# A change to a kernel

A Trainium2 kernel in raw Bass. Each change is traced through the code before it is run; then its result is given, and at the end why.

## The inputs

From the reference program:

~~~python
D_MODEL = 1024
BATCH = 1
SEQ = 512
DEPTH = 1
HEAD_DIM = 64
N_FOX_HEADS = 8
N_SB_HEADS = 8
FOX_WIDTH = N_FOX_HEADS * HEAD_DIM
SB_WIDTH = N_SB_HEADS * HEAD_DIM
MIX_WIDTH = FOX_WIDTH + SB_WIDTH
IN_COLS = 3 * FOX_WIDTH + 3 * SB_WIDTH + N_FOX_HEADS
Q_BLOCK = 128
N_MEM = 256
N_MEM_HEADS = 4
MEM_HEAD_DIM = D_MODEL // N_MEM_HEADS
D_FF = ((8 * D_MODEL // 3 + 255) // 256) * 256
CONV_WIDTH = 3
EPS = 1e-6
DEPTH_2 = 2
CHUNK = 64
N_A = DEPTH_2 // 2
N_B = DEPTH_2 - N_A
GMLP_BLOCK = 128
GATE_DIM = 2 * D_MODEL
A_GROUPS = 8
A_GROUP_DIM = GATE_DIM // A_GROUPS
B_HEADS = 8
QK_NOPE = 128
QK_ROPE = 64
V_HEAD = 128
Q_LORA = 384
KV_LORA = 256
ROPE_THETA = 10000.0
D_FF_2 = 4 * D_MODEL
_drawn_inputs = setup_inputs
def setup_inputs(seed=0):
    out = dict(first_inputs(seed))
    for name, value in second_inputs(seed + 1).items():
        if name != "x":
            out[name + "_2"] = value
    return out
def setup_inputs(seed=0):
    import zlib
    import numpy as np
    out = dict(_drawn_inputs(seed))
    spreads = {}
    factors = {'fox_out_g': 4.748,
     'sb_out_g': 4.637,
     'xattn_norm_g': 8.0,
     'mem_norm_g': 8.0,
     'ffn_norm_g': 4.35,
     'conv_b': 4.477,
     'a_ln_v_g_2': 4.817,
     'a_ln_v_b_2': 8.0,
     'b_q_norm_g_2': 8.0,
     'kv_src_norm_g_2': 4.44,
     'kv_a_norm_g_2': 3.653}
    for name, (base, spread) in spreads.items():
        noise = np.random.default_rng([zlib.crc32(name.encode()), seed]).standard_normal(out[name].shape)
        drawn = base * np.exp(spread * noise) if base else spread * noise
        out[name] = __import__('jax').numpy.asarray(drawn.astype(out[name].dtype))
    for name, factor in factors.items():
        out[name] = (out[name] * factor).astype(out[name].dtype)
    return out
~~~

## The kernel

This version passes the check below. Parts that the changes do not touch are left out, as marked.

~~~python
from contextlib import ExitStack
import numpy as np
import concourse.bass as bass
from concourse import mybir
F32 = mybir.dt.float32
F32R = mybir.dt.float32r
I32 = mybir.dt.int32
ALU = mybir.AluOpType
ACT = mybir.ActivationFunctionType
AX = mybir.AxisListType
P = 128
S = 512
D = 1024
KT = D // P
TT = S // P
NMEM = 256
# ... lines 17 to 20 left out
D_FF = 2816
# ... lines 22 to 24 left out
NOPE, ROPE, VH = 128, 64, 128
# ... lines 26 to 30 left out
SLOT = 2048
COLS = 256
# ... lines 33 to 38 stand in the diff
    [("conv_w2", 44), ("conv_b", 44), ("final_norm_g", 8), ("mix0", 8), ("mix1", 8), ("mlp0", 8), ("mlp1", 8)],
    [("a_ln_v_g_2", 16), ("a_ln_v_b_2", 16), ("b_q_norm_g_2", 3), ("kv_src_norm_g_2", 8),
# ... lines 41 to 49 left out
class Count:
    def __init__(self):
        self.n = 0
def weight_stream(w):
    def columns(name, first, n=COLS, tiles=2):
# ... lines 55 to 63 left out
    def quarter(name, granule, half, tiles=4):
# ... lines 65 to 92 left out
    down = lambda name, n: [quarter(name, n, half) for half in range(2)]
    out = tokens("w_in", 0) + [columns("w_in", 6 * HEADS * HD, n=HEADS, tiles=1)]
    out += [columns("w_in", HEADS * HD, tiles=3), columns("w_in", HEADS * HD + COLS, tiles=6), ("tiles", 2)]
    out += tokens("w_in", 2) + mkv(0, 1, 2, 3) + tokens("w_in", 5) + w_in(3) + w_in(4)
# ... lines 97 to 103 stand in the diff
    for n in range(4):
        out += [("tiles", 2)] * (n == 3) + tokens("a_w_in_2", GATE // 512 + n)
    out += [("tiles", 2)]
    out += gate_u[0:7] + [("tiles", 4)] + gate_u[7:8]
# ... lines 108 to 120 stand in the diff
                                    / np.float32(ROPE))).astype(np.float32), 4).reshape(P, 1), name="inv_freq")
    with ExitStack() as ctx:
        def sb(name, shape, dt=F32):
            return ctx.enter_context(nc.sbuf_tensor(name, shape, dt))
        def sem(name):
            return ctx.enter_context(nc.semaphore(name))
        raw = sb("raw", [P, 2, SLOT])
        w_hi = sb("w_hi", [P, 2, SLOT], F32R)
        w_lo = sb("w_lo", [P, 2, SLOT], F32R)
# ... lines 130 to 132 left out
        g_hi = sb("g_hi", [P, 4, S], F32R)
        g_lo = sb("g_lo", [P, 4, S], F32R)
# ... lines 135 to 142 left out
        def at(start, *shape):
            n = int(np.prod(shape))
            v = arena[:, start:start + n]
            if len(shape) == 2:
                return v.rearrange("p (a b) -> p a b", b=shape[1])
            return v
# ... lines 149 to 163 left out
        t_buf, r_buf, t_four = at(19456, 2, S), at(20480, 2, S), at(19456, 4, S)
        stick = at(20480, S + 1)
# ... lines 166 to 172 stand in the diff
        diag, diag_kv = at(19456, 2, S), at(4096, S)
        mla_q, mla_k, mla_v, mla_qr = at(0, 8, S), at(4096, 8, S), at(8192, TT, 1024), at(12288, 4, S)
# ... lines 175 to 181 left out
        last_g, last_s = at(0, 4, S), at(2048, 4, S)
        sums = {name: at(4096 + 1024 * j, 2, S) for j, name in enumerate(("P3", "P4", "P5", "P6", "P7"))}
        turned_first, turned_last = at(9216, 2, S), at(10240, 2, S)
        quarters, second_form, final_gain = at(11264, 2, SLOT), at(15360, 1024), at(16384, 8, P)
# ... lines 186 to 196 left out
        bank = [ctx.enter_context(nc.psum_tensor(f"bank{i}", [P, S], F32)) for i in range(8)]
        tile_bank, s_bank, pt_bank, o_bank = bank[0:4], bank[4:6], bank[6], bank[7]
# ... lines 199 to 227 left out
        w_loaded = [sem("w_loaded0"), sem("w_loaded1")]
        w_hi_done = sem("w_hi_done")
        w_split = sem("w_split")
        w_split_pool = sem("w_split_pool")
        tile_full = sem("tile_full")
        tile_taken = sem("tile_taken")
# ... lines 234 to 240 left out
        std_done = sem("std_done")
# ... lines 242 to 246 left out
        act_out = sem("act_out")
        t_made = sem("t_made")
# ... lines 249 to 255 left out
        o_taken = sem("o_taken")
# ... lines 257 to 269 left out
        y_std = sem("y_std")
# ... lines 271 to 276 stand in the diff
        out_vector = sem("out_vector")
        out_scalar = sem("out_scalar")
        stored = sem("stored")
        def cols_view(t, slot):
            return t[:, slot, :].rearrange("p (k n) -> p k n", n=COLS)
        def rows_view(t, slot):
            return t[:, slot, :].rearrange("p (k n) -> p k n", k=2)
        def quarter_view(t, slot):
            return t[:, slot, :].rearrange("p (k n) -> p k n", k=4)
        def gain(name, i=0):
            c = COLUMN[name] + i
            return vec[:, c:c + 1]
# ... lines 289 to 325 left out
        def keys(kind, i):
# ... lines 327 to 342 stand in the diff
                CHUNKS.append(item)
                ENDS.append(passed)
        START.append(passed)
        MLP_AT = (NOT_SHARED, len(CHUNKS))
# ... lines 347 to 355 stand in the diff
            size, _, _, used = CHUNKS[c]
            at = slice(j * size // PIECES, (j + 1) * size // PIECES)
            views = [t[:, slot_of(c), at] for t in (w_hi, w_hi if c == GATE_CHUNK else w_lo, raw)]
# ... lines 359 to 368 left out
        LAST = GRANULES - 1
        PRODUCTS = ("P1", "P2", "P6", "P4", "P7", "P5", "P3")
        FORM_OF = {"P1": "B11", "P2": "B21", "P6": "T2", "P4": "T4", "P7": "T3", "P5": "T1", "P3": "B22"}
# ... lines 372 to 375 left out
        KEPT = {"P1": (s_bank[0], s_bank[1]), "P2": (pt_bank, o_bank)}
        def jobs_of(m, n):
            return TURN_JOBS[2 * n - 2:2 * n] if m == 1 and 1 <= n <= 4 else []
        class Blocks:
# ... lines 380 to 394 left out
            def step(self, kind, n, tiles, pieces):
                self.first_tile[kind, n] = START[self.m] + self.tiles
                self.tiles += tiles
                self.kept += kind in KEPT
                for j in range(pieces):
                    self.piece_at[kind, n, j] = len(self.used_by)
                    self.place.append((len(self.used_by) + self.skipped) % 4)
                    self.used_by.append((kept_full, self.kept) if kind in KEPT else (tile_full, START[self.m] + self.tiles))
            def lows(self, kind, n, j=0):
                return by_vector(MLP_AT[self.m]) + self.piece_at[kind, n, j] + 1
            def up_slot(self, c):
                return (MLP_AT[self.m] + c + self.m) % 2
            def up_loads(self, c):
                slot = self.up_slot(c)
                before = loads[slot] if self.m else loads_before[slot]
                return before + 16 * (c // 2 + 1)
            def source(self, kind, n, j=0):
                if kind == "up":
                    return raw[:, self.up_slot(n), 1024 * j:1024 * j + 1024]
                if kind == "down":
                    return quarters[:, n, 1024 * j:1024 * j + 1024]
                return {"B11": b11, "B21": b21, "B22": b22, "T1": first_form[self.m], "T2": second_form, "T3": b12,
                        "T4": fourth_form[self.m]}[FORM_OF[kind]]
            def ring(self, t, kind, n, j=0):
                at = self.place[self.piece_at[kind, n, j]]
                return t[:, at // 2, 1024 * (at % 2):1024 * (at % 2) + 1024]
            def wait_place(self, engine, p):
                before = [q for q in range(p) if self.place[q] == self.place[p]]
                if before:
                    done, value = self.used_by[before[-1]]
                    engine.wait_ge(done, value)
# ... lines 426 to 432 stand in the diff
        MLP = [Blocks(m) for m in range(2)]
        assert [b.tiles for b in MLP] == [MLP_TILES, MLP_TILES + 8] and len(MLP[0].used_by) == MLP_PIECES
        by_half = [[x[:, 4 * half:4 * half + 4, 256 * t:256 * t + 256] for half in range(2)] for t in range(2)]
        b11, b21, b12, b22 = [quarters[:, j // 2, 1024 * (j % 2):1024 * (j % 2) + 1024] for j in range(4)]
        a11, a21 = [last_g[:, 0:2, 256 * t:256 * t + 256] for t in range(2)]
        a12, a22 = [last_g[:, 2:4, 256 * t:256 * t + 256] for t in range(2)]
        s1, s2, s3, s4 = [last_s[:, j, :].rearrange("p (k n) -> p k n", k=2) for j in range(4)]
        block = ctx.enter_context(nc.Block())
        @block.sync
        def _(sp):
            x_cols = x_in.rearrange("(t p) n -> p t n", p=P)
            first_rows = w["w_in"].rearrange("(k p) n -> p k n", p=P)
            for k in range(2):
                sp.dma_start(x_stage[:, :, P * k:P * k + P], x_cols[:, :, P * k:P * k + P]).then_inc(x_first[k], 16)
                sp.dma_start(quarter_view(raw, 0)[:, k:k + 1, :], first_rows[:, k:k + 1, 0:512]).then_inc(w_first[k], 16)
# ... lines 448 to 452 left out
            def load_mlp(m):
                b = MLP[m]
                up_cols = w[f"w1_{m}"].rearrange("(k p) n -> p k n", p=P)
                down_rows = w[f"w2_{m}"].rearrange("(k p) n -> p k n", p=P)
                def load_up(c):
                    slot = b.up_slot(c)
                    sp.dma_start(cols_view(raw, slot), up_cols[:, :, COLS * c:COLS * c + COLS]).then_inc(w_loaded[slot], 16)
                def load_quarter(n, half):
                    sp.dma_start(quarter_view(quarters, half), down_rows[:, 4 * n:4 * n + 4, 512 * half:512 * half + 512])\
                      .then_inc(quarter_loaded[half], 16)
# ... lines 463 to 470 left out
                sp.wait_ge(w_split, b.lows("up", 0, 1))
                load_up(2)
                for n in range(LAST):
                    for c in (2 * n + 3, 2 * n + 4):
                        if c < 2 * GRANULES:
                            sp.wait_ge(w_split, b.lows("up", c - 2, 1))
                            load_up(c)
                    sp.wait_ge(w_split, b.lows("P2", n))
                    sp.wait_ge(form_made, 28 * m + 4 * n + 3)
                    load_quarter(n + 1, 0)
                    sp.wait_ge(w_split, b.lows("P3", n))
                    load_quarter(n + 1, 1)
            def wait_split(c):
# ... lines 484 to 498 stand in the diff
                for dst, src in parts(raw[:, slot, :]):
                    sp.dma_start(dst, src).then_inc(w_loaded[slot], 16)
            load_mlp(1)
            out_tiles = out.rearrange("(t p) n -> p t n", p=P)
            def store(t, half, block, made, n):
                sp.wait_ge(made, n)
                sp.dma_start(out_tiles[:, t, 512 * half:512 * half + 512], block[:, t % 2, :]).then_inc(stored, 16)
# ... lines 506 to 511 left out
            sp.wait_ge(stored, 16 * 8)
# ... lines 513 to 620 left out
        def _(pe):
# ... lines 622 to 627 left out
            def next_bank():
                if tile.n >= 4:
                    pe.wait_ge(tile_taken, tile.n - 3)
                return tile_bank[tile.n % 4]
            def full(last):
                last.then_inc(tile_full, 1)
                tile.n += 1
            def split_sum(dst, stationary, moving, arrive=None, part=None):
                n = len(stationary)
                for k in part or range(n):
                    (a_hi, a_lo), (b_hi, b_lo) = stationary[k], moving[k]
                    if arrive is not None:
                        pe.wait_ge(h_ready, arrive + k + 1)
                    nc.tensor.matmul(dst, a_hi, b_hi, start=(k == 0), stop=False)
                    nc.tensor.matmul(dst, a_hi, b_lo, start=False, stop=False)
                    last = nc.tensor.matmul(dst, a_lo, b_hi, start=False, stop=(k == n - 1))
                return last
            def h_tiles(n=KT, first=0, cut=slice(0, S)):
                return [(h_hi[:, first + k, cut], h_lo[:, first + k, cut]) for k in range(n)]
# ... lines 647 to 1016 left out
            back(3)
# ... lines 1018 to 1033 stand in the diff
                                                ones[:, 0:1], start=True, stop=True)
                last.then_inc(stat_full, 2)
# ... lines 1036 to 1236 left out
        def _(dve):
# ... lines 1238 to 1240 left out
            def keep_order(ins):
                ins.then_inc(own, 1)
                mine.n += 1
            def settle():
                dve.wait_ge(own, mine.n)
            low_n = Count()
            def split_low(pieces=PIECES):
                for _ in range(pieces):
                    if low_n.n < PIECES * len(CHUNKS):
                        c, j = low_n.n // PIECES, low_n.n % PIECES
                        low_n.n += 1
                        if j == 0 or not SHARED[c]:
                            hi, lo, src = split_piece(c, j)
                            dve.wait_ge(w_hi_done, highs(c) + j + 1)
                            V.tensor_tensor(lo, src, hi.bitcast(F32), ALU.subtract).then_inc(w_split, 1)
            def take(fn):
                dve.wait_ge(tile_full, tile.n + 1)
                b = tile_bank[tile.n % 4]
                fn(b).then_inc(tile_taken, 1)
                tile.n += 1
# ... lines 1261 to 1277 left out
            def sum_squares(s, n_tiles):
# ... lines 1279 to 1281 left out
                while n > 1:
                    m = n // 2
                    ins = V.tensor_tensor(s[:, 0:m, :], s[:, 0:m, :], s[:, n - m:n, :], ALU.add)
# ... lines 1285 to 1567 left out
            taps = Count()
            def w_col(name, pair, j):
                return gain(name, 2 * pair + (j % 2) + 22 * (j // 2))
            def take_first_up():
                def first_up(j):
                    take(lambda b: V.tensor_tensor(conv_u[:, j, 2:], b[:], rstd[:, 0, :], ALU.mult))
# ... lines 1574 to 1586 stand in the diff
                                           ALU.mult, ALU.mult).then_inc(tap_made, 1)
                    taps.n += 1
            def first_taps():
                for j in range(4):
                    acts.n += 1
                    dve.wait_ge(act_out, acts.n)
                    keep_order(V.scalar_tensor_tensor(conv_y[:, j, :], conv_u[:, j, 1:S + 1], w_col("conv_w1", 0, j),
                                                      conv_y[:, j, :], ALU.mult, ALU.add))
                for j in range(4):
                    dve.wait_ge(own, mine.n - 3 + j)
# ... lines 1597 to 1615 stand in the diff
                else:
                    dve.wait_ge(t_made, made.n)
                lows_done()
# ... lines 1619 to 1626 stand in the diff
                    if pair < 10:
                        lo_g(pair, j, t_buf[:, j, :])
                    else:
                        low_half(h_lo[:, 6 + j, :], h_hi[:, 6 + j, :], t_buf[:, j, :], None, h_ready)
# ... lines 1631 to 1645 stand in the diff
            sum_squares(sq, KT)
            sum_squares(sq_normed, KT)
# ... lines 1648 to 1651 left out
            V.tensor_tensor(both, both, of_x, ALU.mult).then_inc(t_made, 1)
# ... lines 1653 to 1816 left out
                    take(lambda b: V.scalar_tensor_tensor(sums["P4"][:, j, :], b[:], -1.0, sums["P4"][:, j, :],
                                                          ALU.mult, ALU.add))
                elif t < 2:
                    take(lambda b: V.tensor_tensor(sums["P3"][:, j, :], b[:], sums["P3"][:, j, :], ALU.add))
# ... lines 1821 to 2059 left out
        def _(act):
            A = nc.scalar.activation
            tile, hi_n, made, stats, acts, unit = (Count() for _ in range(6))
# ... lines 2063 to 2067 left out
            def split_high(pieces=PIECES):
                for _ in range(pieces):
                    if high_n.n < PIECES * len(CHUNKS):
                        c, j = high_n.n // PIECES, high_n.n % PIECES
# ... lines 2072 to 2077 stand in the diff
                                act.wait_ge(tile_full, MLP[0].first_tile["down", c - NOT_SHARED] + 4)
                            elif c >= 2:
                                act.wait_ge(tile_full, ENDS[c - 2])
                        A(hi, src, ACT.Copy).then_inc(w_hi_done, 1)
# ... lines 2082 to 2084 left out
            def taken(n=1):
                tile.n += n
                act.wait_ge(tile_taken, tile.n)
            def squares(s, n, src):
                A(s[:, n, :], src, ACT.Square).then_inc(sq_done, 1)
            def high_half(dst, src, scale=1.0):
                A(dst, src, ACT.Copy, scale=scale).then_inc(hi_done, 1)
# ... lines 2092 to 2129 left out
            def hi_g(granule, from_t=True):
                for j in range(2):
                    if from_t:
                        made.n += 1
                        act.wait_ge(t_made, made.n)
                    high_half(g_hi[:, 2 * (granule % 2) + j, :], t_buf[:, j, :])
# ... lines 2136 to 2283 left out
            def mem_split(g):
                if g % 2:
                    act.wait_ge(o_taken, start_group + g + 1)
                    if g // 2 >= 2:
                        act.wait_ge(tile_full, start_tile + 8 * (g // 2 - 1))
# ... lines 2289 to 2294 left out
            def high_of_scaled():
                for n in range(KT):
                    act.wait_ge(tap_made, n + 1)
                    if n < KT - 1:
                        act.wait_ge(h_passed, n + 1)
# ... lines 2300 to 2343 stand in the diff
                high_half(h_hi[:, 6 + j, :], t_buf[:, j, :])
            down()
# ... lines 2346 to 2348 left out
            for n in range(KT):
                A(sq_normed[:, n, :], x[:, n, :], ACT.Square, scale=gain("final_norm_g", n)).then_inc(sq_done, 1)
            root(None, rstd_col[:, 0:4], None, col_bank[:, 0:4], D)
            made.n += 1
            act.wait_ge(t_made, made.n)
# ... lines 2354 to 2422 left out
                act.wait_ge(tile_taken, b.first_tile["up", 2 * n + j // 2] + j % 2 + 1)
# ... lines 2424 to 2468 left out
                tile.n = b.first_tile["down", 0]
# ... lines 2470 to 2616 left out
~~~

## The check

Each version is built for the chip and then run in the instruction-level simulator with its race detector on. The run must end, and the outputs must be finite and agree with the reference within bounds. A version can fail by a data race, a semaphore race, a deadlock, NaN or inf, wrong values, a read of memory that it has not written, or a refusal by the build. The simulator fills memory that was never written with NaN and refuses most reads of bytes that still belong to an earlier tile.

## Change 1, to the kernel above

~~~diff
--- before.py
+++ after.py
@@ -33,6 +33,8 @@
 PIECES = 2
 GATE_CHUNK = 2
 MLP_TILES, MLP_PIECES = 110, 85
+GATE_GRANULES = 4
+GATE_TILES, GATE_PIECES = 18 * GATE_GRANULES, 15 * GATE_GRANULES
 VECTORS = [
     [("attn_norm_g", 8), ("fox_out_g", 4), ("sb_out_g", 4), ("xattn_norm_g", 8), ("mem_norm_g", 8),
      ("ffn_norm_g", 8), ("conv_w0", 44), ("conv_w1", 44)],
@@ -97,7 +99,9 @@
     out += [quarter("w_mkv", g, half, tiles=1) for half in (2, 3) for g in range(2)] + down("w_out", 0) + down("w_out", 1)
     out += [columns("w_mq", COLS * c) for c in range(4)] + [rows("w_mo", c) for c in range(4)]
     out += [g(0), v(0)]
-    for n in range(5):
+    before_gate = sum(item[0] not in ("tiles", "gate", "mlp1") for item in out)
+    out += [("gate", GATE_TILES)]
+    for n in range(GATE_GRANULES, 5):
         out += [g(2 * n + 1), v(2 * n + 1), g(2 * n + 2), v(2 * n + 2)] + down("w_down", n)
     out += [rows("w_down", 10)]
     gate_u = [columns("a_w_in_2", COLS * c) for c in range(8)]
@@ -108,13 +112,13 @@
     for n in range(4):
         first, second = down("a_w_out_2", n)
         out += [first, ("tiles", 4 if n < 3 else 0), second]
-    not_shared = sum(item[0] not in ("tiles", "mlp1") for item in out)
+    not_shared = sum(item[0] not in ("tiles", "gate", "mlp1") for item in out)
     out += [("mlp1", MLP_TILES)]
     out += [columns("b_w_q_a_2", 0), columns("b_w_q_a_2", 256, n=128, tiles=1)]
     out += [columns("kv_w_a_2", 0), (SLOT, 1, k_rope, P)]
     out += [q_heads(p) for p in range(4)] + [kv_heads(c) for c in range(2)]
     out += [rows("b_w_o_2", c) for c in range(4)]
-    return out, not_shared
+    return out, not_shared, before_gate
 def build(nc, w, out):
     x_in, mem_in = w["x"], w["mem"]
     freq = nc.inline_tensor(np.tile((np.float32(10000.0) ** (-np.arange(0, ROPE, 2, dtype=np.float32)
@@ -166,7 +170,9 @@
         f_z, f_a = at(12800, S), at(13312, S)
         mix_rs = row_stats[:, 0:4]
         conv_u, conv_y, conv_s = at(4096, 4, S + 2), at(6656, 4, S), at(8704, 2, S)
-        h_scaled = at(9728, KT, S)
+        h_scaled = at(0, KT, S)
+        gate_sums = {"P5": at(18432, 2, S), "P6": at(9728, 2, S), "P7": at(20480, 2, S)}
+        gate_forms = {"T1": at(16384, 1024), "T2": at(15360, 1024), "T4": at(17408, 1024)}
         gm_v, gm_u = at(0, TT, GATE), at(8192, 16, S)
         bs_all, ws_t, ws_sum, ws_stage = at(16384, 8, P), at(17408, 8, P), at(18432, 8, P), at(8192, 8, P)
         lat_q, lat_kv, lat_sq, rope_q = at(0, 3, S), at(6656, 2, S), at(4096, 5, S), at(4608, 2, S)
@@ -271,6 +277,13 @@
         y_inv = sem("y_inv")
         y_gained = sem("y_gained")
         h_passed = sem("h_passed")
+        gate_quarter = [sem("gate_quarter0"), sem("gate_quarter1")]
+        gate_form = sem("gate_form")
+        gate_left_made = sem("gate_left_made")
+        gate_left_hi = sem("gate_left_hi")
+        gate_left = sem("gate_left")
+        gate_kept = sem("gate_kept")
+        gate_folded = sem("gate_folded")
         tap_made = sem("tap_made")
         rope_copied = sem("rope_copied")
         rope_used = sem("rope_used")
@@ -327,16 +340,19 @@
             return NMEM if kind == "mem" else P * (i + 1)
         CHUNKS, ENDS, LOADS, START = [], [], [], []
         passed, loads = 0, [0, 0]
-        stream, NOT_SHARED = weight_stream(w)
+        stream, NOT_SHARED, GATE_AT = weight_stream(w)
         def slot_of(c):
             return (c + (c >= NOT_SHARED)) % 2
         for item in stream:
+            if item[0] == "gate":
+                GATE_START, gate_loads_before = passed, loads
+                loads = [n + 16 * 2 * GATE_GRANULES for n in loads]
             if item[0] == "mlp1":
                 START.append(passed)
                 loads_before = loads
                 loads = [n + 16 * 8 for n in loads]
             passed += item[1]
-            if item[0] not in ("tiles", "mlp1"):
+            if item[0] not in ("tiles", "gate", "mlp1"):
                 slot = slot_of(len(CHUNKS))
                 loads[slot] += 16 * (len(CHUNKS) > 0) * len(item[2](raw[:, 0, :]))
                 LOADS.append(loads[slot])
@@ -347,9 +363,9 @@
         MLA_OUT = range(NOT_SHARED + 10, NOT_SHARED + 14)
         SHARED = [c >= NOT_SHARED and c not in MLA_OUT for c in range(len(CHUNKS))]
         def highs(c):
-            return PIECES * c + MLP_PIECES * (c >= NOT_SHARED)
+            return PIECES * c + GATE_PIECES * (c >= GATE_AT) + MLP_PIECES * (c >= NOT_SHARED)
         def by_vector(chunks):
-            return PIECES * chunks - sum(SHARED[:chunks]) + MLP_PIECES * (chunks > NOT_SHARED)
+            return PIECES * chunks - sum(SHARED[:chunks]) + GATE_PIECES * (chunks > GATE_AT) + MLP_PIECES * (chunks > NOT_SHARED)
         def by_pool(chunks):
             return sum(SHARED[:chunks])
         def split_piece(c, j):
@@ -426,7 +442,45 @@
                 else:
                     c = MLP_AT[self.m] - 2
                     engine.wait_ge(tile_full, ENDS[c if slot_of(c) == self.place[p] // 2 else c + 1])
-        highs_before = [PIECES * MLP_AT[0], PIECES * MLP_AT[1] + MLP_PIECES]
+        highs_before = [GATE_PIECES + PIECES * MLP_AT[0], GATE_PIECES + PIECES * MLP_AT[1] + MLP_PIECES]
+        class GateBlocks:
+            def __init__(self):
+                self.tiles, self.kept = 0, 0
+                self.first_tile, self.piece_at, self.used_by, self.place = {}, {}, [], []
+                for n in range(GATE_GRANULES):
+                    for c in range(4 * n, 4 * n + 4):
+                        self.step("up", c, 2, 2)
+                    for name in PRODUCTS:
+                        self.step(name, n, 0 if name in KEPT else 2, 1)
+            def step(self, kind, n, tiles, pieces):
+                self.first_tile[kind, n] = GATE_START + self.tiles
+                self.tiles += tiles
+                self.kept += kind in KEPT
+                for j in range(pieces):
+                    self.piece_at[kind, n, j] = len(self.used_by)
+                    self.place.append((len(self.used_by) + 2 * slot_of(GATE_AT)) % 4)
+                    self.used_by.append((gate_kept, self.kept) if kind in KEPT else (tile_full, GATE_START + self.tiles))
+            def lows(self, kind, n, j=0):
+                return by_vector(GATE_AT) + self.piece_at[kind, n, j] + 1
+            def highs(self, kind, n, j=0):
+                return PIECES * GATE_AT + self.piece_at[kind, n, j] + 1
+            def up_slot(self, c):
+                return slot_of(GATE_AT + c)
+            def source(self, kind, n, j=0):
+                if kind == "up":
+                    return raw[:, self.up_slot(n), 1024 * j:1024 * j + 1024]
+                return {"B11": b11, "B21": b21, "B22": b22, "T3": b12, **gate_forms}[FORM_OF[kind]]
+            def ring(self, t, kind, n, j=0):
+                at = self.place[self.piece_at[kind, n, j]]
+                return t[:, at // 2, 1024 * (at % 2):1024 * (at % 2) + 1024]
+            def wait_place(self, engine, p):
+                if p >= 4:
+                    engine.wait_ge(*self.used_by[p - 4])
+                else:
+                    engine.wait_ge(tile_full, ENDS[GATE_AT - 2 + p // 2])
+        GATE_W = GateBlocks()
+        assert GATE_W.tiles == GATE_TILES and len(GATE_W.used_by) == GATE_PIECES and GATE_PIECES % 4 == 0
+        GATE_LEFTS = {"P1": 1, "P7": 2, "P2": 3, "P4": 3, "P6": 4, "P5": 5, "P3": 6}
         def left_form(t, product):
             tiles, first = LEFT_OF[product]
             return t[:, tiles, first:first + 256]
@@ -484,15 +538,45 @@
                 sp.wait_ge(w_split, by_vector(c + 1))
                 if SHARED[c]:
                     sp.wait_ge(w_split_pool, by_pool(c + 1))
+            def load_gate():
+                up_cols = w["w_up"].rearrange("(k p) n -> p k n", p=P)
+                down_rows = w["w_down"].rearrange("(k p) n -> p k n", p=P)
+                def load_up(c):
+                    first = COLS * (c // 2 + 1) + D_FF * (c % 2)
+                    slot = GATE_W.up_slot(c)
+                    sp.dma_start(cols_view(raw, slot), up_cols[:, :, first:first + COLS]).then_inc(w_loaded[slot], 16)
+                def load_quarter(n, half):
+                    sp.dma_start(quarter_view(quarters, half), down_rows[:, 4 * n:4 * n + 4, 512 * half:512 * half + 512])\
+                      .then_inc(gate_quarter[half], 16)
+                for c in range(2):
+                    wait_split(GATE_AT + c - 2)
+                    load_up(c)
+                sp.wait_ge(o_taken, 16)
+                load_quarter(0, 0)
+                load_quarter(0, 1)
+                for n in range(GATE_GRANULES):
+                    for c in range(4 * n + 2, min(4 * n + 6, 4 * GATE_GRANULES)):
+                        sp.wait_ge(w_split, GATE_W.lows("up", c - 2, 1))
+                        load_up(c)
+                    if n < GATE_GRANULES - 1:
+                        sp.wait_ge(w_split, GATE_W.lows("P2", n))
+                        sp.wait_ge(gate_form, 4 * n + 3)
+                        load_quarter(n + 1, 0)
+                        sp.wait_ge(w_split, GATE_W.lows("P3", n))
+                        load_quarter(n + 1, 1)
             for c, (_, _, parts, _) in enumerate(CHUNKS):
                 if c == 0:
                     continue
+                if c == GATE_AT:
+                    load_gate()
                 if c == 2:
                     sp.dma_start(mem_stage, mem_in.rearrange("(t p) n -> p t n", p=P)).then_inc(mem_loaded, 16)
                 if c == NOT_SHARED:
                     load_mlp(0)
                 if NOT_SHARED <= c < NOT_SHARED + 2:
                     sp.wait_ge(w_split, MLP[0].lows("up", 2 * LAST + 1 - (c - NOT_SHARED), 1))
+                elif GATE_AT <= c < GATE_AT + 2:
+                    sp.wait_ge(w_split, GATE_W.lows("up", 4 * GATE_GRANULES - 2 + c - GATE_AT, 1))
                 elif c >= 2:
                     wait_split(c - 2)
                 slot = slot_of(c)
@@ -1018,16 +1102,53 @@
             by_feature(arrive=h_n.n, between=lambda: stat(sq[:, 0, :]))
             h_n.n += KT
             by_feature(passing=True)
-            for n in range(5):
+            def gate_up(c):
+                pe.wait_ge(w_split, GATE_W.lows("up", c, 1))
+                halves = [[GATE_W.ring(t, "up", c, j).rearrange("p (k n) -> p k n", n=COLS) for j in range(2)] for t in (w_hi, w_lo)]
+                for j in range(2):
+                    cut = slice(P * j, P * j + P)
+                    weights = [tuple(of[k // 4][:, k % 4, cut] for of in halves) for k in range(KT)]
+                    full(split_sum(next_bank()[:], weights, h_tiles(), h_n.n if c == 0 and j == 0 else None))
+                if c == 0:
+                    h_n.n += KT
+            def gate_product(n, name):
+                pe.wait_ge(w_split, GATE_W.lows(name, n))
+                pe.wait_ge(gate_left, 6 * n + GATE_LEFTS[name])
+                w_form = [GATE_W.ring(t, name, n).rearrange("p (k n) -> p k n", k=2) for t in (w_hi, w_lo)]
+                left = [left_form(t, name) for t in (g_hi, g_lo)]
+                kept = name in KEPT
+                if n == 0 and name == "P1":
+                    pe.wait_ge(std_done, stats.n)
+                for t in range(2):
+                    dst = (KEPT[name][t] if kept else next_bank())[:]
+                    for f in range(2):
+                        region = dst[:, 256 * f:256 * f + 256]
+                        cut = slice(P * (2 * t + f), P * (2 * t + f) + P)
+                        for k in range(2):
+                            (s_hi, s_lo), (m_hi, m_lo) = [x[:, k, cut] for x in w_form], [x[:, k, :] for x in left]
+                            begin = k == 0 and (n == 0 and f == 0 if kept else True)
+                            ends = k == 1 and (n == GATE_GRANULES - 1 or not kept)
+                            nc.tensor.matmul(region, s_hi, m_hi, start=begin, stop=False, skip_group_check=kept)
+                            nc.tensor.matmul(region, s_hi, m_lo, start=False, stop=False, skip_group_check=kept)
+                            last = nc.tensor.matmul(region, s_lo, m_hi, start=False, stop=ends, skip_group_check=kept)
+                    if not kept:
+                        full(last)
+                if kept:
+                    last.then_inc(gate_kept, 1)
+            for n in range(GATE_GRANULES):
+                for c in range(4 * n, 4 * n + 4):
+                    gate_up(c)
+                for name in PRODUCTS:
+                    gate_product(n, name)
+            for n in range(GATE_GRANULES, 5):
                 for c in range(4):
-                    by_feature(arrive=h_n.n if n == 0 and c == 0 else None)
-                    if n == 0 and c == 0:
-                        h_n.n += KT
+                    by_feature()
                 down()
             back(3, in_h=True)
             def two_stats():
                 pe.wait_ge(acc_ready, stats.n + 2)
                 pe.wait_ge(std_done, stats.n)
+                pe.wait_ge(gate_folded, 2)
                 for j, acc in enumerate((sq[:, 0, :], sq_normed[:, 0, :])):
                     for t in range(TT):
                         last = nc.tensor.matmul(col_bank[:, TT * j + t:TT * j + t + 1], acc[:, P * t:P * t + P],
@@ -1574,13 +1695,15 @@
                 first_up(0)
                 scale_normed(range(0, 4))
                 first_up(1)
-                split_low()
+                for j in range(2):
+                    gate_low("up", 0, j)
                 scale_normed(range(4, KT))
                 first_up(2)
                 for n in range(KT):
                     low_half(h_lo[:, n, :], h_hi[:, n, :], h_scaled[:, n, :], None, h_ready)
                 first_up(3)
-                split_low()
+                for j in range(2):
+                    gate_low("up", 1, j)
             def scale_normed(tiles):
                 for n in tiles:
                     V.scalar_tensor_tensor(h_scaled[:, n, :], x[:, n, :], gain("ffn_norm_g", n), rstd[:, 0, :],
@@ -1597,19 +1720,20 @@
                     V.scalar_tensor_tensor(conv_y[:, j, :], conv_u[:, j, 0:S], w_col("conv_w0", 0, j),
                                            conv_y[:, j, :], ALU.mult, ALU.add).then_inc(t_made, 1)
                     made.n += 1
+            def up_tap(pair, j, between=lambda: None):
+                acts.n += 1
+                dve.wait_ge(act_out, acts.n)
+                bank_of_up = tile_bank[tile.n % 4]
+                V.scalar_tensor_tensor(conv_y[:, j, 1:S], bank_of_up[:, 0:S - 1], w_col("conv_w1", pair, j),
+                                       conv_y[:, j, 1:S], ALU.mult, ALU.add).then_inc(tap_made, 1)
+                taps.n += 1
+                between()
+                dve.wait_ge(tap_made, taps.n)
+                take(lambda b: V.scalar_tensor_tensor(conv_y[:, j, 2:S], b[:, 0:S - 2], w_col("conv_w0", pair, j),
+                                                      conv_y[:, j, 2:S], ALU.mult, ALU.add))
             def up_taps(pair):
                 for j in range(4):
-                    acts.n += 1
-                    dve.wait_ge(act_out, acts.n)
-                    bank_of_up = tile_bank[tile.n % 4]
-                    V.scalar_tensor_tensor(conv_y[:, j, 1:S], bank_of_up[:, 0:S - 1], w_col("conv_w1", pair, j),
-                                           conv_y[:, j, 1:S], ALU.mult, ALU.add).then_inc(tap_made, 1)
-                    taps.n += 1
-                    if j % 2:
-                        split_low()
-                    dve.wait_ge(tap_made, taps.n)
-                    take(lambda b: V.scalar_tensor_tensor(conv_y[:, j, 2:S], b[:, 0:S - 2], w_col("conv_w0", pair, j),
-                                                          conv_y[:, j, 2:S], ALU.mult, ALU.add))
+                    up_tap(pair, j, split_low if j % 2 else lambda: None)
             def gated(pair):
                 if pair:
                     dve.wait_ge(tile_taken, tile.n)
@@ -1619,8 +1743,113 @@
                 for j in range(2):
                     acts.n += 1
                     dve.wait_ge(act_out, acts.n)
-                    V.tensor_tensor(t_buf[:, j, :], conv_s[:, j, :], conv_y[:, 2 + j, :], ALU.mult).then_inc(t_made, 1)
+                    dst = last_g[:, 2 * (pair % 2) + j, :] if pair < 2 * GATE_GRANULES else t_buf[:, j, :]
+                    V.tensor_tensor(dst, conv_s[:, j, :], conv_y[:, 2 + j, :], ALU.mult).then_inc(t_made, 1)
                     made.n += 1
+            def gate_low(kind, n, j=0):
+                dve.wait_ge(w_hi_done, GATE_W.highs(kind, n, j))
+                V.tensor_tensor(GATE_W.ring(w_lo, kind, n, j), GATE_W.source(kind, n, j),
+                                GATE_W.ring(w_hi, kind, n, j).bitcast(F32), ALU.subtract).then_inc(w_split, 1)
+            def gate_low_left(name, src, n_hi):
+                dve.wait_ge(gate_left_hi, n_hi)
+                V.tensor_tensor(left_form(g_lo, name), src, left_form(g_hi, name).bitcast(F32), ALU.subtract)\
+                 .then_inc(gate_left, 1)
+            def gate_take(n, name, t):
+                if name in ("P3", "P4"):
+                    dst = (by_half[1][0] if name == "P4" else by_half[0][1])[:, 2 * t:2 * t + 2, :]
+                    op = ALU.subtract if name == "P4" else ALU.add
+                    take(lambda bank: V.tensor_tensor(dst, dst, bank.rearrange("p (a b) -> p a b", b=256), op))
+                elif n == 0:
+                    take(lambda bank: V.tensor_copy(gate_sums[name][:, t, :], bank[:]))
+                else:
+                    take(lambda bank: V.tensor_tensor(gate_sums[name][:, t, :], bank[:], gate_sums[name][:, t, :], ALU.add))
+            def gate_granule(n):
+                lefts, forms = 6 * n, 4 * n
+                t1, t2, t4 = [gate_forms[name] for name in ("T1", "T2", "T4")]
+                dve.wait_ge(t_made, made.n)
+                V.tensor_tensor(s3, a11, a21, ALU.subtract).then_inc(gate_left_made, 1)
+                gate_low_left("P1", a11, lefts + 1)
+                for half in range(2):
+                    dve.wait_ge(gate_quarter[half], 16 * (n + 1))
+                V.tensor_tensor(t1, b12, b11, ALU.subtract).then_inc(gate_form, 1)
+                gate_low_left("P7", s3, lefts + 2)
+                dve.wait_ge(gate_form, forms + 1)
+                V.tensor_tensor(t2, b22, t1, ALU.subtract).then_inc(gate_form, 1)
+                up_tap(2 * n + 1, 0)
+                dve.wait_ge(gate_form, forms + 2)
+                V.tensor_tensor(t4, t2, b21, ALU.subtract).then_inc(gate_form, 1)
+                gate_low("up", 4 * n + 2, 0)
+                up_tap(2 * n + 1, 1, lambda: gate_low("up", 4 * n + 2, 1))
+                V.tensor_tensor(b12, b22, b12, ALU.subtract).then_inc(gate_form, 1)
+                up_tap(2 * n + 1, 2)
+                gate_low("up", 4 * n + 3, 0)
+                up_tap(2 * n + 1, 3, lambda: gate_low("up", 4 * n + 3, 1))
+                gated(2 * n + 1)
+                dve.wait_ge(t_made, made.n)
+                V.tensor_tensor(s2, a22, s3, ALU.subtract).then_inc(gate_left_made, 1)
+                V.tensor_tensor(s1, a21, a22, ALU.add).then_inc(gate_left_made, 1)
+                dve.wait_ge(gate_left_made, forms + 2)
+                V.tensor_tensor(s4, a12, s2, ALU.subtract).then_inc(gate_left_made, 1)
+                dve.wait_ge(gate_left_hi, lefts + 3)
+                V.tensor_tensor(g_lo[:, 2:4, :], last_g[:, 2:4, :], g_hi[:, 2:4, :].bitcast(F32), ALU.subtract)\
+                 .then_inc(gate_left, 1)
+                up_tap(2 * n + 2, 0)
+                gate_low("P1", n)
+                up_tap(2 * n + 2, 1, lambda: gate_low("P2", n))
+                up_tap(2 * n + 2, 2)
+                gate_low("P6", n)
+                up_tap(2 * n + 2, 3, lambda: gate_low("P4", n))
+                gate_low_left("P6", s2, lefts + 4)
+                gate_low("P7", n)
+                gate_take(n, "P6", 0)
+                gate_low_left("P5", s1, lefts + 5)
+                gate_low("P5", n)
+                gate_take(n, "P6", 1)
+                gate_low_left("P3", s4, lefts + 6)
+                gate_take(n, "P4", 0)
+                gate_low("P3", n)
+                gate_take(n, "P4", 1)
+                if n < GATE_GRANULES - 1:
+                    follow = [lambda c=c, j=j: gate_low("up", c, j) for c in (4 * n + 4, 4 * n + 5) for j in range(2)]
+                else:
+                    follow = [lambda: split_low(1)] * 4
+                follow[0]()
+                gate_take(n, "P7", 0)
+                gate_take(n, "P7", 1)
+                follow[1]()
+                gate_take(n, "P5", 0)
+                gate_take(n, "P5", 1)
+                follow[2]()
+                gated(2 * n + 2)
+                gate_take(n, "P3", 0)
+                gate_take(n, "P3", 1)
+                follow[3]()
+            def gate_fold():
+                p5, p6, p7 = [gate_sums[name].rearrange("p a (c n) -> p (a c) n", n=256) for name in ("P5", "P6", "P7")]
+                c11, c12, c21, c22 = by_half[0][0], by_half[0][1], by_half[1][0], by_half[1][1]
+                def in_order(dst, a, b):
+                    keep_order(V.tensor_tensor(dst, a, b, ALU.add))
+                dve.wait_ge(tile_taken, tile.n)
+                dve.wait_ge(gate_kept, 2 * GATE_GRANULES)
+                for dst in (c11, p6):
+                    for t in range(2):
+                        part = dst[:, 2 * t:2 * t + 2, :]
+                        in_order(part, KEPT["P1"][t].rearrange("p (a b) -> p a b", b=256), part)
+                settle()
+                for t in range(2):
+                    part = c11[:, 2 * t:2 * t + 2, :]
+                    V.tensor_tensor(part, KEPT["P2"][t].rearrange("p (a b) -> p a b", b=256), part, ALU.add)\
+                     .then_inc(gate_folded, 1)
+                in_order(c12, c12, p6)
+                in_order(p7, p7, p6)
+                settle()
+                in_order(c12, c12, p5)
+                in_order(c21, c21, p7)
+                in_order(c22, c22, p7)
+                settle()
+                keep_order(V.tensor_tensor(c22, c22, p5, ALU.add))
+                settle()
+                dve.wait_ge(gate_folded, 2)
             def gated_low(pair):
                 dve.wait_ge(t_made, made.n)
                 for j in range(2):
@@ -1631,15 +1860,18 @@
             take_first_up()
             first_taps()
             gated(0)
-            gated_low(0)
-            for n in range(5):
-                up_taps(2 * n + 1)
-                gated(2 * n + 1)
-                gated_low(2 * n + 1)
-                up_taps(2 * n + 2)
-                gated(2 * n + 2)
-                if n < 4:
-                    down(then=lambda: gated_low(2 * n + 2))
+            for n in range(GATE_GRANULES):
+                gate_granule(n)
+            gated_low(2 * GATE_GRANULES)
+            up_tap(9, 0)
+            gate_fold()
+            up_tap(9, 1, split_low)
+            up_tap(9, 2)
+            up_tap(9, 3, split_low)
+            gated(9)
+            gated_low(9)
+            up_taps(10)
+            gated(10)
             down(middle=lambda: gated_low(10))
             back("final, mix0")
             split_low()
@@ -2072,6 +2304,9 @@
                         hi, _, src = split_piece(c, j)
                         if c == 0:
                             act.wait_ge(w_first[2], 16)
+                        elif GATE_AT <= c < GATE_AT + 2:
+                            act.wait_ge(w_loaded[slot_of(c)], LOADS[c])
+                            act.wait_ge(*GATE_W.used_by[GATE_PIECES - 4 + 2 * (c - GATE_AT) + j])
                         elif j == 0:
                             act.wait_ge(w_loaded[slot_of(c)], LOADS[c])
                             if NOT_SHARED <= c < NOT_SHARED + 2:
@@ -2300,44 +2535,111 @@
                     else:
                         act.wait_ge(tile_full, tile.n + 4)
                     high_half(h_hi[:, n, :], h_scaled[:, n, :])
-            def up(granule):
+            def last_tap(pair, j, src):
+                c = 2 * pair + (j % 2) + 22 * (j // 2)
+                A(conv_y[:, j, :], src, ACT.Identity, scale=gain("conv_w2", c), bias=gain("conv_b", c)).then_inc(act_out, 1)
+                acts.n += 1
+            def up_tap(pair, j):
+                act.wait_ge(tile_full, tile.n + 1)
+                last_tap(pair, j, tile_bank[tile.n % 4][:])
+                tile.n += 1
+            def silu(j):
+                A(conv_s[:, j, :], conv_y[:, j, :], ACT.Silu).then_inc(act_out, 1)
+                acts.n += 1
+            def gate_high(kind, n, j=0):
+                if kind == "up":
+                    slot = GATE_W.up_slot(n)
+                    act.wait_ge(w_loaded[slot], gate_loads_before[slot] + 16 * (n // 2 + 1))
+                elif FORM_OF[kind][0] == "T":
+                    act.wait_ge(gate_form, 4 * n + {"T1": 1, "T2": 2, "T4": 3, "T3": 4}[FORM_OF[kind]])
+                else:
+                    act.wait_ge(gate_quarter[int(kind == "P3")], 16 * (n + 1))
+                GATE_W.wait_place(act, GATE_W.piece_at[kind, n, j])
+                A(GATE_W.ring(w_hi, kind, n, j), GATE_W.source(kind, n, j), ACT.Copy).then_inc(w_hi_done, 1)
+            def gate_left_of(n, name, src, made_before, used):
+                if made_before:
+                    act.wait_ge(gate_left_made, 4 * n + made_before)
+                if used:
+                    act.wait_ge(*GATE_W.used_by[GATE_W.piece_at[used]])
+                A(left_form(g_hi, name), src, ACT.Copy).then_inc(gate_left_hi, 1)
+            def first_up():
+                for j in range(2):
+                    gate_high("up", 0, j)
+                high_of_scaled()
+                for j in range(4):
+                    taken()
+                    last_tap(0, j, conv_u[:, j, 2:])
+                    if j < 2:
+                        gate_high("up", 1, j)
+                made.n += 4
+                for j in range(2):
+                    act.wait_ge(t_made, made.n - 3 + j)
+                    silu(j)
+            def gate_granule(n):
+                assert tile.n == GATE_W.first_tile["up", 4 * n]
                 first = tile.n
-                if granule == 0:
-                    split_high()
-                    high_of_scaled()
+                before = lambda name: (name, n - 1, 0) if n else None
+                made.n += 2
+                act.wait_ge(t_made, made.n)
+                gate_left_of(n, "P1", a11, 0, before("P3"))
+                gate_left_of(n, "P7", s3, 1, before("P7"))
+                up_tap(2 * n + 1, 0)
+                up_tap(2 * n + 1, 1)
+                gate_high("up", 4 * n + 2, 0)
+                gate_high("up", 4 * n + 2, 1)
+                for j in range(2):
+                    act.wait_ge(tile_taken, first + 1 + j)
+                    silu(j)
+                up_tap(2 * n + 1, 2)
+                up_tap(2 * n + 1, 3)
+                gate_high("up", 4 * n + 3, 0)
+                gate_high("up", 4 * n + 3, 1)
+                made.n += 2
+                act.wait_ge(t_made, made.n)
+                if n:
+                    act.wait_ge(*GATE_W.used_by[GATE_W.piece_at["P5", n - 1, 0]])
+                A(g_hi[:, 2:4, :], last_g[:, 2:4, :], ACT.Copy).then_inc(gate_left_hi, 1)
+                up_tap(2 * n + 2, 0)
+                up_tap(2 * n + 2, 1)
+                gate_high("P1", n)
+                gate_high("P2", n)
+                for j in range(2):
+                    act.wait_ge(tile_taken, first + 5 + j)
+                    silu(j)
+                up_tap(2 * n + 2, 2)
+                up_tap(2 * n + 2, 3)
+                gate_high("P6", n)
+                gate_high("P4", n)
+                gate_left_of(n, "P6", s2, 2, ("P1", n, 0))
+                gate_high("P7", n)
+                gate_left_of(n, "P5", s1, 3, ("P2", n, 0))
+                gate_high("P5", n)
+                gate_left_of(n, "P3", s4, 4, ("P6", n, 0))
+                gate_high("P3", n)
+                tile.n += 10
+                for c in (4 * n + 4, 4 * n + 5):
+                    for j in range(2):
+                        if n < GATE_GRANULES - 1:
+                            gate_high("up", c, j)
+                        else:
+                            split_high(1)
+            def last_up(pair):
+                first = tile.n
                 for j in range(4):
-                    if j % 2 and granule:
+                    if j % 2:
                         split_high()
-                    c = 2 * granule + (j % 2) + 22 * (j // 2)
-                    if granule == 0:
-                        taken()
-                        src = conv_u[:, j, 2:]
-                    else:
-                        act.wait_ge(tile_full, tile.n + 1)
-                        src = tile_bank[tile.n % 4][:]
-                        tile.n += 1
-                    A(conv_y[:, j, :], src, ACT.Identity, scale=gain("conv_w2", c),
-                      bias=gain("conv_b", c)).then_inc(act_out, 1)
-                    acts.n += 1
-                    if granule == 0 and j == 0:
-                        split_high()
-                if granule == 0:
-                    made.n += 4
+                    up_tap(pair, j)
                 for j in range(2):
-                    if granule:
-                        act.wait_ge(tile_taken, first + 1 + j)
-                    else:
-                        act.wait_ge(t_made, made.n - 3 + j)
-                    A(conv_s[:, j, :], conv_y[:, j, :], ACT.Silu).then_inc(act_out, 1)
-                    acts.n += 1
-            up(0)
-            hi_g(0)
-            for n in range(5):
-                up(2 * n + 1)
-                hi_g(2 * n + 1)
-                up(2 * n + 2)
-                if n < 4:
-                    down(then=lambda: hi_g(2 * n + 2))
+                    act.wait_ge(tile_taken, first + 1 + j)
+                    silu(j)
+            first_up()
+            for n in range(GATE_GRANULES):
+                gate_granule(n)
+            act.wait_ge(tile_full, tile.n)
+            hi_g(8)
+            last_up(9)
+            hi_g(9)
+            last_up(10)
             for j in range(2):
                 made.n += 1
                 act.wait_ge(t_made, made.n)
~~~

### Trace

1. Hunks in order.
- Constants: 4 gate granules, 72 tiles, 60 pieces.
- Stream: a `("gate", 72)` item replaces the chunks of granules 0 to 3. GATE_AT is returned.
- Arena: `h_scaled` moves to 0. `gate_sums` and `gate_forms` are new.
- Seven semaphore names are added, one of them a pair.
- Counters: `loads`, `highs`, `by_vector`, `highs_before`.
- `GateBlocks` holds ring places, use waits and sources.
- SP: `load_gate`, and waits for the two chunks after it.
- PE: `gate_up`, `gate_product`, and a `gate_folded` wait before `two_stats`.
- DVE: `up_tap`, `gate_granule`, `gate_fold`. `gated` writes `last_g` for pairs below 8.
- ACT: split waits, `last_tap`, `up_tap`, `silu`, `gate_granule`, `last_up`, touching `conv_y`, `conv_s` and `act_out`.

2. Stream counts. A granule has 4 up chunks of 2 tiles and five products of 2 tiles, 18 in all. Its pieces are 8 + 7 = 15. Four granules give 72 and 60, as the assert demands. Sixteen up loads make 8 per slot, 128 counts, and `16 * 2 * GATE_GRANULES` is 128. `loads` is rebound to a new list there, so `gate_loads_before` keeps the old values.

3. Columns. For c=0, `first` is 256, g(1). For c=1 it is 256 + D_FF, v(1). For c=15 it is 2048 + D_FF, v(8). The ordinary stream resumes with g(9). No column is lost.

4. Arena. `h_scaled` is 0..4096, `conv_u` 4096..6152, `conv_y` 6656..8704, `conv_s` 8704..9728. P6 is 9728..10752, quarters 11264..15360, T2 to 16384, T1 to 17408, T4 to 18432, P5 to 19456, `t_buf` to 20480, P7 to 21504. None of these overlap. `last_g` and `last_s` lie over `h_scaled`. Does `gated(0)` overwrite it too early? DVE has read all of it in its `low_half` calls by then. The helper's wait on ACT's high halves is left out.

5. Algebra. s3 = a11-a21, s2 = a22-s3, s1 = a21+a22, s4 = a12-s2. t1 = b12-b11, t2 = b22-t1, t4 = t2-b21, and b12 becomes b22-b12. The fold gives c11 += P1+P2 and c12 += P1+P6+P5, with P3 added earlier. It gives c21 += P1+P6+P7, with P4 subtracted earlier, and c22 += P1+P6+P7+P5. This is the seven-product form, correct block by block.

6. Kept banks. `begin` is true only for n=0, f=0, k=0. That write clears the bank's written bits, so the f=1 region finds them clear and overwrites, then accumulates. The Trainium skill's PSUM page describes this idiom for disjoint columns of one bank. In unkept banks the second start comes after the first region is finished. Sound.

7. Left operands. On both engines the order is P1, P7, tiles 2:4, P6, P5, P3, counts 1 to 6. `GATE_LEFTS` gives P2 and P4 the value 3. ACT asks for `gate_left_made` 1, 2, 3, 4 for s3, s2, s1, s4, the order in which DVE makes them. Each DVE low waits for `gate_left_hi`, which also protects the s buffers from being rewritten in the next granule. `LEFT_OF` is left out.

8. Ring. Piece 8 (P1) waits for piece 4, the tiles of up 4n+2. Piece 12 (P7) waits for P1's `gate_kept`, and piece 14 (P3) for P6's tiles. Each is an earlier job on PE, so no cycle appears here.

9. `act_out`, which orders `conv_y` between ACT and DVE. For pair 0, ACT issues four taps and then two silus. DVE's `first_taps` waits for 1 to 4 and `gated(0)` for 5 and 6. These agree, and the base is 6.

10. Pair 1, granule 0. ACT issues `up_tap(2 * n + 1, 0)`, `up_tap(2 * n + 1, 1)`, then two `silu(j)`, and only afterwards `up_tap(2 * n + 1, 2)` and `up_tap(2 * n + 1, 3)`. Each increments `act_out` once: tap0 7, tap1 8, silu0 9, silu1 10, tap2 11, tap3 12.
DVE issues `up_tap` for j = 0, 1, 2, 3, each with `acts.n += 1` and `dve.wait_ge(act_out, acts.n)`. So it waits for 7, 8, 9, 10, and `gated(1)` for 11 and 12. At j=2 the wait for 9 is met by silu0, while the tap it needs is number 11.

11. Does something else order that pair of accesses? The first DVE instruction of `up_tap(1, 2)` reads `bank_of_up` and reads and writes `conv_y[:, 2, 1:S]`. ACT's `A(conv_y[:, j, :], src, ACT.Identity, ...)` writes the same bytes from the same bank. Before it DVE has waited for `tap_made`, `tile_full` of the previous tile, `w_hi_done` of up chunk 2 and `gate_form`. ACT issues the highs of chunk 2 before the silus, so that wait does not cover tap2. The highs of chunk 3 come after tap3, but DVE waits for them only after its own tap 2.
On ACT's side, `up_tap` waits only for `tile_full`. Its silu waits on `tile_taken` name tiles 0 and 1. Nothing makes ACT's tap2 follow or precede DVE's tap 2.

12. PSUM side. The same DVE instruction reads tile 2's bank with no `tile_full` wait of its own, since ACT's tap was meant to imply one. After silu0 it can read that bank while PE writes it or ACT reads it. The PSUM page calls two engines on one bank and quadrant at once a collision.

13. Does it repeat? Pair 2 has the same ACT order, taps 0 and 1, silus, taps 2 and 3, against DVE's 0, 1, 2, 3. All four granules do. At `last_up(9)` ACT issues four taps and then silus, which agrees again. Totals agree at 6 per pair, so nothing hangs: silu0 needs only tile 0 taken, and DVE's `take` waits for a real `tile_full`.

14. Is it a semaphore race instead? All `act_out` increments come from ACT in a fixed order. The value is deterministic and merely names the wrong instruction, so the fault shows on the data.

15. Rest, briefly. `gate_fold` waits for `gate_kept` 8 and settles between dependent adds. `gate_folded` reaches 2 and frees the kept banks. Each fold add has at most one PSUM input.

16. Weighing. The arithmetic, counts and ring places hold. The reordered silus shift the `act_out` numbering by two against DVE's waits, from pair 1 on. ACT's and DVE's writes of `conv_y[:, 2]` are then unordered on every schedule. Wrong values would follow from the lost tap, but the race detector should meet the unordered pair first. The forecast is a data race.

Verdict before the run: it fails with a data race (chance of passing: 4 in 100).

### Result

The version failed with a data race.

~~~text
PsumBankConflict: PSUM bank conflict (core 0): DVE READ(bank2) and the earlier PE WRITE(bank2) both use PSUM bank 2, partitions 0-31, and nothing orders them: the earlier instruction is PE instruction #2213 and engine DVE is only synchronized with PE instructions through #2189.
Prior Instruction I-3611 :  PE Matmult out=[dt.float32@bank2_set:[[512, 128], [1, 512]]] in=[dt.float32r@h_hi_set+3584:[[4096, 128], [1, 512]], dt.float32r@w_lo_set+1792:[[4096, 128], [1, 128]]] start_tensor_calc=False stop_tensor_calc=True tile_size=(128, 128) tile_position=(0, 0)  update:S[tile_full]++1
Current Instruction I-13140 : DVE TensorScalarPtr wait:S[act_out]>=12 out=[dt.float32@arena_set+7681:[[21504, 128], [1, 511]]] in=[dt.float32@bank2_set:[[512, 128], [1, 511]], dt.float32@vec_set+108:[[309, 128], [1, 1]], dt.float32@arena_set+7681:[[21504, 128], [1, 511]]] op0=AluOpType.mult reverse0=False op1=AluOpType.add reverse1=False apply_transpose=False is_tensor_scalar_addr=False is_scalar_tensor_tensor=True is_tensor_tensor_scan=False negate_second_output=False  update:S[tap_made]++1
~~~

## Trying a fix

Steps 10 to 13 found this. `arena_set+7681` is `conv_y[:, 2, 1:]`; there the wait `act_out` >= 12, step 10's 9 on a base likely three higher, is met by silu0, and bank2 is step 12's bank. ACT must issue all four taps before the silus, in both pairs.

~~~diff
--- before.py
+++ after.py
@@ -2588,9 +2588,9 @@
                 gate_high("up", 4 * n + 2, 0)
                 gate_high("up", 4 * n + 2, 1)
+                up_tap(2 * n + 1, 2)
+                up_tap(2 * n + 1, 3)
                 for j in range(2):
                     act.wait_ge(tile_taken, first + 1 + j)
                     silu(j)
-                up_tap(2 * n + 1, 2)
-                up_tap(2 * n + 1, 3)
                 gate_high("up", 4 * n + 3, 0)
                 gate_high("up", 4 * n + 3, 1)
@@ -2604,9 +2604,9 @@
                 gate_high("P1", n)
                 gate_high("P2", n)
+                up_tap(2 * n + 2, 2)
+                up_tap(2 * n + 2, 3)
                 for j in range(2):
                     act.wait_ge(tile_taken, first + 5 + j)
                     silu(j)
-                up_tap(2 * n + 2, 2)
-                up_tap(2 * n + 2, 3)
                 gate_high("P6", n)
                 gate_high("P4", n)
~~~

Each DVE tap now waits for ACT's tap of the same j, and `gated` waits for the silus; six increments per pair remain. No cycle appears: taps 2 and 3 need tiles whose banks DVE has already freed, and the silus need takes whose weight highs ACT has already issued. The risk is a fault behind this one, in the later granules, the fold or an arena overlap with left-out lines. A pass is more likely than not. Chance of passing: 77 in 100.

The patched version passed the check.

The run confirms the reordering for the simulator (the patched version was not run on a chip). It cures the fault: each tap wait again names its own tap. It gives up issuing the silus ahead of taps 2 and 3. "ACT must issue all four taps before the silus" is too strong, since DVE's waits could instead be renumbered to ACT's order. "likely three higher" rested on left-out lines. Neither hunk was run alone.

## Why change 1 failed

A wait orders only what comes before the increment that meets it; the rule comes from the code and the message. Before the change, `up` issued four taps and then the silus, so DVE's consecutive counts each named a tap, and that tap's `tile_full` wait covered the bank. A chip could be harmed too: by the PSUM page, such a same-bank overlap raises `PSUM_COLLISION`, and a colliding read mostly gets wrong data.

The trace in hindsight. The forecast was right. Step 10 decided it, and step 12 named the reported pair, PE's write against DVE's read of tile 2's bank.

Step 9 is false in "the base is 6": the message's wait makes it 9, so three increments precede `first_up`, in left-out lines. Its "waits for 1 to 4" is 4 to 7, and "5 and 6" is 8 and 9.

Step 10 carries the slip: "tap0 7, tap1 8, silu0 9, silu1 10, tap2 11, tap3 12" should be 10 to 15, and "waits for 7, 8, 9, 10" should be 10 to 13, with `gated(1)` at 14 and 15. Likewise "the wait for 9" is the wait for 12, and the tap it needs is number 14, not 11. The offset between the two engines is unchanged.

Step 16 expected the detector to meet the `conv_y[:, 2]` pair of ACT and DVE; it reported step 12's pair on bank 2 instead.

The failing run bears out step 11: had any wait put DVE behind ACT's tap 2, which waits for `tile_full`, DVE would have been synchronized with #2213. The patched version's pass fits step 13's finding that the remaining counts agree. `LEFT_OF` (step 7) and the wait inside DVE's `low_half` (step 4) rested on left-out lines.

To carry over. When a change reorders one engine's instructions that share a counting semaphore, check each consumer's wait against the producer's new order, even if the totals still agree; where it no longer covers the instruction that it needs, renumber the wait or restore the order. Also check what a PSUM reader loses if its `tile_full` order came only through that semaphore.
